# A change to a kernel

A Trainium2 kernel in Tile for eight cores. Each change is traced through the code before it is run; then its result is given, and at the end why.

## The inputs

From the reference program:

~~~python
D_MODEL = 2048
BATCH = 1
SEQ = 512
DEPTH = 2
N_EVEN = (DEPTH + 1) // 2
N_ODD = DEPTH // 2
W_A = D_MODEL // 2
W_B = D_MODEL // 2
HEAD_DIM = 64
CONV_A = 3
CONV_B = 31
W_C = D_MODEL
POOL_WINDOWS = (2, 4, 8, 16)
N_POOL_GROUPS = len(POOL_WINDOWS)
G_C = W_C // N_POOL_GROUPS
EVEN_IN = 4 * W_A + 3 * W_B
ODD_IN = 2 * W_C
EPS = 1e-6
kernel_name = "hybrid_shortconv_conformer_pool_sandwich"
_drawn_inputs = setup_float32
def setup_float32(seed: int = 0) -> dict:
    key = jax.random.key(0)
    ks = jax.random.split(key, 24)
    f32 = jnp.float32
    def nrm(k, shape, scale):
        return jax.random.normal(k, shape, f32) * scale
    def gain(k, shape):
        return 1.0 + 0.05 * jax.random.normal(k, shape, f32)
    return {
        "x": jax.random.normal(ks[0], (BATCH, SEQ, D_MODEL), f32),
        "e_norm_pre": gain(ks[1], (N_EVEN, D_MODEL)),
        "e_norm_post": gain(ks[2], (N_EVEN, D_MODEL)),
        "e_w_in": nrm(ks[3], (N_EVEN, D_MODEL, EVEN_IN), D_MODEL ** -0.5),
        "e_a_conv": nrm(ks[4], (N_EVEN, CONV_A, W_A), CONV_A ** -0.5),
        "e_b_conv": nrm(ks[5], (N_EVEN, CONV_B, W_B), CONV_B ** -0.5),
        "e_b_conv_bias": nrm(ks[6], (N_EVEN, W_B), 0.02),
        "e_b_ln_g": gain(ks[7], (N_EVEN, W_B)),
        "e_b_ln_b": nrm(ks[8], (N_EVEN, W_B), 0.02),
        "e_w_out": nrm(ks[9], (N_EVEN, W_A + W_B, D_MODEL), (W_A + W_B) ** -0.5),
        "o_norm_pre": gain(ks[10], (N_ODD, D_MODEL)),
        "o_norm_post": gain(ks[11], (N_ODD, D_MODEL)),
        "o_w_in": nrm(ks[12], (N_ODD, D_MODEL, ODD_IN), D_MODEL ** -0.5),
        "o_c_w": nrm(ks[13], (N_ODD, N_POOL_GROUPS, G_C, G_C), G_C ** -0.5),
        "o_c_b": nrm(ks[14], (N_ODD, N_POOL_GROUPS, G_C), 0.02),
        "o_c_scale": gain(ks[15], (N_ODD, W_C)),
        "o_w_out": nrm(ks[16], (N_ODD, W_C, D_MODEL), W_C ** -0.5),
    }
def setup_float32(seed=0):
    import zlib
    import numpy as np
    out = dict(_drawn_inputs(seed))
    spreads = {}
    factors = {'e_b_conv_bias': 3.101, 'e_b_ln_b': 6.75}
    for name, (base, spread) in spreads.items():
        noise = np.random.default_rng([zlib.crc32(name.encode()), seed]).standard_normal(out[name].shape)
        drawn = base * np.exp(spread * noise) if base else spread * noise
        out[name] = __import__('jax').numpy.asarray(drawn.astype(out[name].dtype))
    for name, factor in factors.items():
        out[name] = (out[name] * factor).astype(out[name].dtype)
    return out
def setup_inputs():
    return {k: jnp.asarray(v).astype(jnp.bfloat16) for k, v in setup_float32(0).items()}
~~~

## The kernel

This version passes the check below. Lines that stand in the diff are not repeated here, as marked.

~~~python
# ... lines 1 to 6 stand in the diff
ALL = ("core_a", "core_b", "hbm")
EPS = 1e-6
D = 2048
WB = 1024
def input_shard_spec():
    return {
        "e_norm_post": (None, ALL),
        "e_a_conv": (None, None, ALL),
        "e_b_conv": (None, None, ALL),
        "e_b_conv_bias": (None, ALL),
        "e_b_ln_g": (None, ALL),
        "e_b_ln_b": (None, ALL),
        "e_w_out": (None, None, ALL),
        "o_norm_pre": (None, ALL),
        "o_norm_post": (None, ALL),
        "o_c_w": (None, ("core_a", "core_b"), None, "hbm"),
        "o_c_b": (None, ("core_a", "core_b"), "hbm"),
# ... lines 24 to 29 stand in the diff
    f32 = mybir.dt.float32
    i32 = mybir.dt.int32
# ... lines 32 to 38 stand in the diff
    with (
        tc.tile_pool(name="sb", bufs=1) as P,
        tc.tile_pool(name="wk", bufs=2) as W,
        tc.tile_pool(name="pacc", bufs=4, space=PSUM) as PA,
        tc.tile_pool(name="ptr", bufs=2, space=PSUM) as PT,
        tc.tile_pool(name="pms", bufs=2, space=PSUM) as PM,
    ):
        xt = P.tile([64, 2048], bf, name="xt")
        hT = [P.tile([128, 8, 16, 32], bf, name=f"hT{h}") for h in range(2)]
        w0 = [P.tile([128, 16, 128], bf, name=f"w0_{b}") for b in range(7)]
        wo0 = P.tile([128, 16, 256], bf, name="wo0")
        w1 = [P.tile([128, 16, 256], bf, name=f"w1_{b}") for b in range(2)]
        cw = P.tile([128, 4, 256], bf, name="cw")
        wo1 = P.tile([128, 16, 256], bf, name="wo1")
        xo = P.tile([128, 4, 256], bf, name="xo")
        gp0 = P.tile([128, 256], bf, name="gp0")
        gp1 = P.tile([128, 256], bf, name="gp1")
        g0r = P.tile([16, 128], bf, name="g0r")
# ... lines 57 to 69 stand in the diff
        xv = x[0].rearrange("(t p) d -> p t d", p=128)
        wv = ins["e_w_in"][0].rearrange("(k p) (b n) -> p k b n", p=128, b=7)
        AX_, AB_, AC_, AZ_, BV_, BG_, BZ_ = range(7)
        dma = nc.sync.dma_start
        dma(out=xt[0:32], in_=x[0][bass.ds(pid * 32, 32), :])
        dma(out=xt[32:64], in_=x[0][bass.ds(pid * 32 + 256, 32), :])
        dma(out=g0r[:], in_=ins["e_norm_pre"][0].rearrange("(k p) -> k p", p=128))
        def load_w0(b, k0, k1):
            return dma(out=w0[b][:, k0:k1], in_=wv[:, k0:k1, b, bass.ds(pid * 128, 128)])
        load_w0(BG_, 0, 8)
        load_w0(BG_, 8, 16)
        held = [load_w0(BV_, 0, 8)]
        rows = {}
        nrow = 0
        nc.vector.memset(prm[:], 0.0)
        for name, ap in (
            ("bconv", ins["e_b_conv"][0]),
            ("bbias", ins["e_b_conv_bias"][:, :]),
            ("aconv", ins["e_a_conv"][0]),
            ("lng", ins["e_b_ln_g"][:, :]),
            ("lnb", ins["e_b_ln_b"][:, :]),
            ("g1", ins["o_norm_pre"][0].rearrange("(k p) -> k p", p=128)),
            ("cb", ins["o_c_b"][0, 0].rearrange("(k p) -> k p", p=128)),
            ("cs", ins["o_c_scale"][0].rearrange("(k p) -> k p", p=128)),
        ):
            n = ap.shape[0]
            rows[name] = nrow
            dma(out=prm[nrow : nrow + n, :], in_=ap)
# ... lines 98 to 104 stand in the diff
        dma(out=gp1[:], in_=ins["o_norm_post"][0].partition_broadcast(128))
        wo0v = ins["e_w_out"][0].rearrange("(k p) n -> p k n", p=128)
        w1v = ins["o_w_in"][0].rearrange("(k p) (b n) -> p k b n", p=128, b=2)
        wo1v = ins["o_w_out"][0].rearrange("(k p) n -> p k n", p=128)
        for k0 in (8, 0):
            paced.append(dma(out=wo0[:, k0 : k0 + 8], in_=wo0v[:, k0 : k0 + 8]))
        for b in range(2):
            for k0 in (0, 8):
# ... lines 113 to 119 stand in the diff
            after(paced[i], paced[i - 2])
        ident = P.tile([128, 128], bf, name="ident")
        ones = P.tile([128, 128], bf, name="ones")
        mhalf = P.tile([128, 2], f32, name="mhalf")
        nc.vector.memset(ones[:], 1.0)
        nc.vector.memset(mhalf[:], -0.5)
        nc.gpsimd.affine_select(
# ... lines 127 to 150 stand in the diff
        hx = [P.tile([128, 16, 32], bf, name=f"hx{h}") for h in range(2)]
        def xnorm():
            pp = PM.tile([128, 512], f32, name="pm")
            nc.tensor.matmul(pp[:, 0:16], lhsT=g0r[:], rhs=ident[0:16, 0:16], start=True, stop=True)
            nc.vector.tensor_copy(g0c[:], pp[:, 0:16])
            ss = P.tile([64, 2], f32, name="ss")
            junk = P.tile([64, 2, 1024], bf, name="junk")
            nc.scalar.activation(junk[:, 0], xt[:, 0:1024], AF.Square, scale=D ** -0.5, accum_out=ss[:, 0:1])
            nc.vector.tensor_tensor_reduce(
                out=junk[:, 1], in0=xt[:, 1024:2048], in1=xt[:, 1024:2048], op0=ALU.mult, op1=ALU.add,
                scale=1.0 / D, scalar=0.0, accum_out=ss[:, 1:2],
            )
            ms = P.tile([64, 1], f32, name="ms")
            nc.vector.scalar_tensor_tensor(
                out=ms[:], in0=ss[:, 0:1], scalar=EPS, in1=ss[:, 1:2], op0=ALU.add, op1=ALU.add
            )
            r = P.tile([64, 1], f32, name="r0")
            pw(r[:], ms[:])
            dr = P.tile([64, 64], bf, name="dr")
            nc.vector.tensor_scalar(out=dr[:], in0=ident[0:64, 0:64], scalar1=r[:, 0:1], scalar2=None, op0=ALU.mult)
            ps = [PT.tile([128, 8, 64], f32, name="pT") for _ in range(2)]
            for k in range(16):
                nc.tensor.matmul(
                    ps[k // 8][:, k % 8], lhsT=xt[:, k * 128 : k * 128 + 128], rhs=dr[:], start=True, stop=True
                )
            for h in range(2):
                for i in range(2):
                    last = nc.vector.tensor_tensor(
                        out=hx[h][:, 8 * i : 8 * i + 8], in0=ps[i][:, :, 32 * h : 32 * h + 32],
                        in1=g0c[:, 8 * i : 8 * i + 8].unsqueeze(2).to_broadcast([128, 8, 32]), op=ALU.mult,
                    )
                cc.remote_dma_broadcast_einops(
                    hT[h][:].rearrange("p r k t -> p r (k t)"), hx[h][:].rearrange("p k t -> p (k t)"),
                    remote_sem=sem(), repeat="R p f -> S p R f",
                )
                cc.wait_inc(S[-1], 16, acquire=[hT[h][:]])
            after(gate, last)
        pc = P.tile([128, 64], f32, name="pc")
        def params():
            pp = PM.tile([128, 512], f32, name="pm")
            nc.tensor.matmul(pp[:, 0:64], lhsT=prm[:], rhs=ident[0:64, 0:64], start=True, stop=True)
            nc.scalar.copy(pc[:], pp[:, 0:64])
        def col(name, i=0):
            c = rows[name] + i
            return pc[:, c : c + 1]
        dgB = [P.tile([128, 128], bf, name=f"dgB{j}") for j in range(31)]
        dgA = [P.tile([128, 128], bf, name=f"dgA{j}") for j in range(3)]
        def diags():
            for j in range(31):
                nc.vector.tensor_scalar(
                    out=dgB[j][:], in0=ident[:], scalar1=col("bconv", j), scalar2=0.5, op0=ALU.mult, op1=ALU.mult
                )
            for j in range(3):
                nc.vector.tensor_scalar(
                    out=dgA[j][:], in0=ident[:], scalar1=col("aconv", j), scalar2=None, op0=ALU.mult
                )
        yst = [P.tile([128, 4], f32, name=f"yst{q}") for q in range(4)]
        def xstat():
            for q in range(4):
                jk = W.tile([128, 256], bf, name="jk")
                nc.scalar.activation(jk[:], xo[:, q], AF.Square, scale=D ** -0.5, accum_out=yst[q][:, 3:4])
        glu = P.tile([128, 30 + 512], bf, name="glu")
# ... lines 213 to 225 stand in the diff
        def convB(h):
            ps = PA.tile([128, 512], f32, name="acc")
            for j in range(31):
                nc.tensor.matmul(
                    ps[:, 0:256], lhsT=dgB[j][:], rhs=glu[:, 256 * h + j : 256 * h + j + 256],
                    start=(j == 0), stop=(j == 30),
                )
            sq = P.tile([128, 256], bf, name="sq", bufs=2)
            nc.scalar.activation(cbt[h][:], ps[:, 0:256], AF.Identity, bias=col("bbias"))
            nc.scalar.activation(sq[:], ps[:, 0:256], AF.Square, bias=col("bbias"))
            return sq
        def lnstat(h, sq):
            pst = PM.tile([128, 512], f32, name="pm")
            for tt in range(2):
                sl = slice(tt * 128, tt * 128 + 128)
                nc.tensor.matmul(pst[:, tt : tt + 1], lhsT=cbt[h][:, sl], rhs=ones[:, 0:1], start=True, stop=True)
# ... lines 242 to 249 stand in the diff
            nc.vector.tensor_reduce(out=dst, in_=src.rearrange("p r f -> p f r"), axis=AX.X, op=ALU.add)
        def lnscal(h):
            sm = W.tile([128, 4], f32, name="lsm")
            sum8(sm[:], lnr[h][:])
            mu = W.tile([128, 2], f32, name="lmu")
            nc.vector.tensor_scalar(out=mu[:], in0=sm[:, 0:2], scalar1=1.0 / WB, scalar2=None, op0=ALU.mult)
            ex = W.tile([128, 2], f32, name="lex")
            nc.vector.tensor_scalar(
                out=ex[:], in0=sm[:, 2:4], scalar1=1.0 / WB, scalar2=EPS, op0=ALU.mult, op1=ALU.add
            )
            m2 = W.tile([128, 2], f32, name="lm2")
            nc.vector.tensor_tensor(out=m2[:], in0=mu[:], in1=mu[:], op=ALU.mult)
            var = W.tile([128, 2], f32, name="lvar")
            nc.vector.tensor_tensor(out=var[:], in0=ex[:], in1=m2[:], op=ALU.subtract)
            nc.vector.tensor_scalar(out=var[:], in0=var[:], scalar1=EPS, scalar2=None, op0=ALU.max)
            a = W.tile([128, 2], f32, name="la")
            pw(a[:], var[:])
            b = W.tile([128, 2], f32, name="lb")
            nc.vector.scalar_tensor_tensor(
                out=b[:], in0=mu[:], scalar=-1.0, in1=a[:], op0=ALU.mult, op1=ALU.mult
            )
            dg = P.tile([128, 2, 2, 128], bf, name="ldg", bufs=2)
            for tt in range(2):
                for i, s in enumerate((a, b)):
                    nc.vector.tensor_scalar(
                        out=dg[:, i, tt], in0=ident[:], scalar1=s[:, tt : tt + 1], scalar2=None, op0=ALU.mult
                    )
            return dg
        def lnapply(h, dg, sbz):
            pb = PM.tile([128, 512], f32, name="pm")
            for i in range(2):
                nc.tensor.matmul(
                    pb[:, i * 256 : i * 256 + 256], lhsT=ones[:], rhs=dg[:, i].rearrange("p t f -> p (t f)"),
                    start=True, stop=True,
                )
            t1 = P.tile([128, 256], f32, name="lt1", bufs=2)
            nc.vector.tensor_tensor(out=t1[:], in0=cbt[h][:], in1=pb[:, 0:256], op=ALU.mult)
            nc.vector.tensor_tensor(out=t1[:], in0=t1[:], in1=pb[:, 256:512], op=ALU.add)
            sy = P.tile([128, 256], bf, name="lsy", bufs=2)
            nc.scalar.activation(sy[:], t1[:], AF.Silu, scale=col("lng"), bias=col("lnb"))
            ub = P.tile([128, 256], bf, name="ub", bufs=2)
            nc.vector.tensor_tensor(out=ub[:], in0=sy[:], in1=sbz[:], op=ALU.mult)
            cc.remote_dma_broadcast_einops(uB[h][:], ub[:], remote_sem=sem(), repeat="R p f -> S p R f")
            cc.wait_inc(S[-1], 16, acquire=[uB[h][:]])
        def mm0(h, b):
            ps = PA.tile([128, 512], f32, name="acc")
            for k in range(16):
                nc.tensor.matmul(
                    ps[:, 0:256].rearrange("p (r t) -> p r t", r=8), lhsT=w0[b][:, k], rhs=hT[h][:, :, k],
                    start=(k == 0), stop=(k == 15),
                )
            return ps
        def silu_of(ps, name):
            t = P.tile([128, 256], bf, name=name, bufs=2)
            nc.scalar.activation(t[:], ps[:, 0:256], AF.Silu)
            return t
        saz = {}
        axs = {}
        def ax(h):
            ps = mm0(h, AX_)
            axs[h] = P.tile([128, 256], bf, name="axs", bufs=2)
            nc.scalar.copy(axs[h][:], ps[:, 0:256])
        def ac(h):
            ps = mm0(h, AC_)
            nc.vector.tensor_tensor(
                out=acx[:, 2 + 256 * h : 258 + 256 * h], in0=ps[:, 0:256], in1=axs[h][:], op=ALU.mult
# ... lines 316 to 354 stand in the diff
                scale=2.0 / D, scalar=0.0, accum_out=st[:, 1:2],
            )
            jk3 = W.tile([128, 256], bf, name="jk3")
            nc.scalar.activation(jk3[:], yg[:], AF.Square, scale=D ** -0.5, accum_out=st[:, 2:3])
# ... lines 359 to 376 stand in the diff
            )
            b = W.tile([128, 1], f32, name="yb")
            nc.vector.scalar_tensor_tensor(
# ... lines 380 to 477 stand in the diff
                )
            jk = W.tile([128, 256], bf, name="jk")
            nc.scalar.activation(jk[:], ps[:, 0:256], AF.Square, scale=D ** -0.5, accum_out=st[:, 0:1])
# ... lines 481 to 562 stand in the diff
~~~

## The check

Each version is built for the chip and then run in the instruction-level simulator with its race detector on. The run must end, and the outputs must be finite and agree with the reference within bounds. A version can fail by a data race, a semaphore race, a deadlock, NaN or inf, wrong values, a read of memory that it has not written, or a refusal by the build. The simulator fills memory that was never written with NaN and refuses most reads of bytes that still belong to an earlier tile. Tile gives a tile its slot at its first write; tiles of one tag take their slots in the order in which the code first writes them, while other ready work may be reordered; a deadlock over slots is found when the kernel is built.

## Change 1, to the kernel above

~~~diff
--- before.py
+++ after.py
@@ -1,6 +1,10 @@
 import contextlib
+import ml_dtypes
+import numpy as np
 from concourse import mybir
 import concourse.bass as bass
+from concourse.libnrt import PhysicalAddress
+from concourse.replica_groups import get_dma_mask_from_physical, logical_to_physical_core_id
 AF = mybir.ActivationFunctionType
 ALU = mybir.AluOpType
 AX = mybir.AxisListType
@@ -24,6 +28,16 @@
         "o_c_scale": (None, ALL),
         "o_w_out": (None, None, ALL),
     }
+def pool_bands():
+    i, o = np.arange(128)[:, None], np.arange(128)[None, :]
+    out = np.zeros((4, 128, 3, 128), np.float32)
+    for g in range(4):
+        w = 2 << g
+        inside = ((i <= o) & (o - i < w)).astype(np.float32)
+        out[g, :, 0] = inside / w - (i == o)
+        out[g, :, 1] = (o - (i - 128) < w).astype(np.float32) / w
+        out[g, :, 2] = inside / np.minimum(o + 1, w) - (i == o)
+    return out.astype(ml_dtypes.bfloat16)
 def kernel(tc, ins, outs):
     nc = tc.nc
     bf = mybir.dt.bfloat16
@@ -32,7 +46,7 @@
     x, out = ins["x"], outs[0]
     pid = nc.partition_id()
     PSUM = bass.MemoryType.PSUM
-    PE = mybir.EngineType.PE
+    ET = mybir.EngineType
     SYNC = mybir.DependencyInfo(mybir.DependencyClass.Sync, mybir.DependencyReason.DATA)
     def after(inst, other):
         tc.add_manual_dep(inst.ins, other.ins.name, SYNC, reason="pace")
@@ -57,13 +71,14 @@
         prm = P.tile([64, 128], bf, name="prm")
         uA = [P.tile([128, 8, 256], bf, name=f"uA{h}") for h in range(2)]
         uB = [P.tile([128, 8, 256], bf, name=f"uB{h}") for h in range(2)]
-        h1 = [P.tile([128, 2, 8, 2, 128], bf, name=f"h1_{h}") for h in range(2)]
-        pl = [P.tile([128, 8, 2, 256], bf, name=f"pl{h}") for h in range(2)]
+        h1 = [P.tile([128, 8, 2, 128], bf, name=f"h1_{q}") for q in range(4)]
+        pp = [P.tile([128, 2, 128], bf, name=f"pp{q}") for q in range(4)]
+        band = P.tile([128, 3, 128], bf, name="band")
         u1 = [
             hT[q // 2].rearrange("p r k t -> p (r k t)").rearrange("p (q r c t) -> p q r c t", q=2, r=8, c=2)[:, q % 2]
             for q in range(4)
         ]
-        orx = [pl[q // 2].rearrange("p r c f -> p (r c f)").rearrange("p (q r f) -> p q r f", q=2, r=8)[:, q % 2] for q in range(4)]
+        orx = [P.tile([128, 8, 256], bf, name=f"orx{q}") for q in range(4)]
         lnr = [P.tile([128, 8, 4], f32, name=f"lnr{h}") for h in range(2)]
         ysr = [P.tile([128, 8, 4], f32, name=f"ysr{q}") for q in range(4)]
         zsr = [P.tile([128, 8, 1], f32, name=f"zsr{q}") for q in range(4)]
@@ -98,7 +113,7 @@
             nrow += n
         gate = load_w0(BV_, 8, 16)
         paced = [gate]
-        for b in (AX_, AC_, AZ_, AB_, BZ_):
+        for b in (AX_, BZ_, AC_, AZ_, AB_):
             paced.append(load_w0(b, 0, 16))
         paced.append(dma(out=xo[:], in_=xv[:, :, bass.ds(pid * 256, 256)]))
         dma(out=gp0[:], in_=ins["e_norm_post"][0].partition_broadcast(128))
@@ -113,7 +128,11 @@
                 paced.append(
                     dma(out=w1[b][:, k0 : k0 + 8], in_=w1v[:, k0 : k0 + 8, b, bass.ds(pid * 256, 256)])
                 )
-        paced.append(dma(out=cw[:], in_=ins["o_c_w"][0, 0].rearrange("(k p) n -> p k n", p=128)))
+        cwv = ins["o_c_w"][0, 0].rearrange("(j k p) n -> p j k n", p=128, j=2)
+        for j in range(2):
+            paced.append(dma(out=cw[:, 2 * j : 2 * j + 2], in_=cwv[:, bass.ds((pid + j) % 2, 1)]))
+        bands = nc.inline_tensor(pool_bands(), name="pool_bands")
+        paced.append(dma(out=band[:], in_=bands[bass.ds(pid // 2, 1)]))
         for k0 in (0, 8):
             paced.append(dma(out=wo1[:, k0 : k0 + 8], in_=wo1v[:, k0 : k0 + 8]))
         for i in range(2, len(paced)):
@@ -127,24 +146,6 @@
             out=ident[:], in_=ones[:], pattern=[[-1, 128]], compare_op=ALU.is_equal,
             fill=0.0, base=0, channel_multiplier=1,
         )
-        wtab = P.tile([128, 8], f32, name="wtab")
-        for g in range(4):
-            nc.vector.memset(wtab[:, 2 * g : 2 * g + 2], float(2 << g))
-        win = P.tile([128, 5], f32, name="win")
-        posr = P.tile([128, 15], f32, name="posr")
-        for s in range(15):
-            nc.vector.memset(posr[:, s : s + 1], 1.0 / (s + 1))
-        corr = P.tile([128, 15], f32, name="corr")
-        def window():
-            nc.vector.tensor_copy(win[:, 0:1], wtab[:, bass.ds(pid, 1)])
-            nc.vector.reciprocal(win[:, 1:2], win[:, 0:1])
-            for j in range(3):
-                nc.vector.tensor_scalar(
-                    out=win[:, 2 + j : 3 + j], in0=win[:, 0:1], scalar1=float(4 << j), scalar2=None, op0=ALU.is_ge
-                )
-            nc.vector.tensor_scalar(
-                out=corr[:], in0=posr[:], scalar1=win[:, 0:1], scalar2=1.0, op0=ALU.mult, op1=ALU.max
-            )
         def pw(dst, src):
             nc.gpsimd.tensor_tensor(out=dst, in0=src, in1=mhalf[0 : src.shape[0], 0 : src.shape[1]], op=ALU.pow)
         g0c = P.tile([128, 16], f32, name="g0c")
@@ -213,13 +214,15 @@
         acx = P.tile([128, 2 + 512], bf, name="acx")
         nc.vector.memset(glu[:, 0:30], 0.0)
         nc.vector.memset(acx[:, 0:2], 0.0)
-        def gv(h):
+        ths = {}
+        def gat(h):
             pg = mm0(h, BG_)
-            th = P.tile([128, 256], bf, name=f"th{h}")
-            nc.scalar.activation(th[:], pg[:, 0:256], AF.Tanh, scale=0.5)
+            ths[h] = P.tile([128, 256], bf, name=f"th{h}")
+            nc.scalar.activation(ths[h][:], pg[:, 0:256], AF.Tanh, scale=0.5)
+        def val(h):
             pv = mm0(h, BV_)
             nc.vector.scalar_tensor_tensor(
-                out=glu[:, 30 + 256 * h : 286 + 256 * h], in0=th[:], scalar=1.0, in1=pv[:, 0:256],
+                out=glu[:, 30 + 256 * h : 286 + 256 * h], in0=ths[h][:], scalar=1.0, in1=pv[:, 0:256],
                 op0=ALU.add, op1=ALU.mult,
             )
         cbt = [P.tile([128, 256], bf, name=f"cb{h}") for h in range(2)]
@@ -242,8 +245,6 @@
                 nc.tensor.matmul(pst[:, 2 + tt : 3 + tt], lhsT=sq[:, sl], rhs=ones[:, 0:1], start=True, stop=True)
             st = W.tile([128, 4], f32, name="lst")
             nc.vector.tensor_copy(st[:], pst[:, 0:4])
-            return st
-        def lnsend(h, st):
             cc.remote_dma_broadcast_einops(lnr[h][:], st[:], remote_sem=sem(), repeat="R p f -> S p R f")
             cc.wait_inc(S[-1], 16, acquire=[lnr[h][:]])
         def sum8(dst, src):
@@ -316,39 +317,45 @@
             )
         def az(h):
             saz[h] = silu_of(mm0(h, AZ_), "saz")
-        def ab(h):
+        czs = {}
+        def aconv(h):
             pca = PA.tile([128, 512], f32, name="acc")
             for j in range(3):
                 nc.tensor.matmul(
                     pca[:, 0:256], lhsT=dgA[j][:], rhs=acx[:, 256 * h + j : 256 * h + j + 256],
                     start=(j == 0), stop=(j == 2),
                 )
-            cz = P.tile([128, 256], bf, name="cz", bufs=2)
-            nc.vector.tensor_tensor(out=cz[:], in0=pca[:, 0:256], in1=saz[h][:], op=ALU.mult)
-            ps = mm0(h, AB_)
+            czs[h] = P.tile([128, 256], bf, name="cz", bufs=2)
+            nc.vector.tensor_tensor(out=czs[h][:], in0=pca[:, 0:256], in1=saz[h][:], op=ALU.mult)
+        def ab(h, ps):
             ua = P.tile([128, 256], bf, name="ua", bufs=2)
-            nc.vector.tensor_tensor(out=ua[:], in0=ps[:, 0:256], in1=cz[:], op=ALU.mult)
+            nc.vector.tensor_tensor(out=ua[:], in0=ps[:, 0:256], in1=czs[h][:], op=ALU.mult)
             cc.remote_dma_broadcast_einops(uA[h][:], ua[:], remote_sem=sem(), repeat="R p f -> S p R f")
             cc.wait_inc(S[-1], 16, acquire=[uA[h][:]])
         def bz(h):
             return silu_of(mm0(h, BZ_), "sbz")
         ygt = {}
-        def l0out(q, a_first=False):
+        lps = {}
+        def l0mm(q, ks):
             h, tt = q // 2, q % 2
-            ps = PA.tile([128, 512], f32, name="acc")
-            order = list(range(16)) if a_first else list(range(8, 16)) + list(range(8))
-            for i, k in enumerate(order):
+            if q not in lps:
+                lps[q] = PA.tile([128, 512], f32, name="acc")
+            for k in ks:
                 src = uA[h][:, k] if k < 8 else uB[h][:, k - 8]
                 nc.tensor.matmul(
-                    ps[:, 0:256], lhsT=src[:, tt * 128 : tt * 128 + 128], rhs=wo0[:, k],
-                    start=(i == 0), stop=(i == 15),
-                )
+                    lps[q][:, 0:256], lhsT=src[:, tt * 128 : tt * 128 + 128], rhs=wo0[:, k],
+                    start=(k == 8), stop=(k == 7),
+                )
+        B_ROWS, A_ROWS = range(8, 16), range(8)
+        def l0st1(q):
+            ps = lps[q]
             yg = P.tile([128, 256], bf, name=f"yg{q}")
             ygt[q] = yg
-            st = yst[q]
+            nc.vector.tensor_tensor(out=yg[:], in0=ps[:, 0:256], in1=gp0[:], op=ALU.mult)
             jk = W.tile([128, 256], bf, name="jk")
-            nc.vector.tensor_tensor(out=yg[:], in0=ps[:, 0:256], in1=gp0[:], op=ALU.mult)
-            nc.scalar.activation(jk[:], ps[:, 0:256], AF.Square, scale=D ** -0.5, accum_out=st[:, 0:1])
+            nc.scalar.activation(jk[:], ps[:, 0:256], AF.Square, scale=D ** -0.5, accum_out=yst[q][:, 0:1])
+        def l0st2(q):
+            st, yg = yst[q], ygt[q]
             jk2 = W.tile([128, 256], bf, name="jk2")
             nc.vector.tensor_tensor_reduce(
                 out=jk2[:], in0=yg[:], in1=xo[:, q], op0=ALU.mult, op1=ALU.add,
@@ -359,18 +366,17 @@
             cc.remote_dma_broadcast_einops(ysr[q][:], st[:], remote_sem=sem(), repeat="R p f -> S p R f")
             cc.wait_inc(S[-1], 16, acquire=[ysr[q][:]])
         x1 = [P.tile([128, 256], f32, name=f"x1_{q}") for q in range(4)]
-        vb = P.tile([128, 2, 16 + 512], f32, name="vb")
-        nc.vector.memset(vb[:, :, 0:16], 0.0)
-        own = P.tile([128, 2, 2, 256], bf, name="own")
-        def h1make(q):
-            h, qq = q // 2, q % 2
-            yg = ygt[q]
-            sm = W.tile([128, 4], f32, name="ysm")
+        vn = [P.tile([128, 256], bf, name=f"vn{q}") for q in range(4)]
+        r1s, sms, r2s = {}, {}, {}
+        def h1a(q):
+            sm = sms[q] = P.tile([128, 4], f32, name=f"ysm{q}")
             sum8(sm[:], ysr[q][:])
             ms = W.tile([128, 1], f32, name="yms")
             nc.vector.tensor_scalar(out=ms[:], in0=sm[:, 0:1], scalar1=EPS, scalar2=None, op0=ALU.add)
-            r1 = W.tile([128, 1], f32, name="yr1")
-            pw(r1[:], ms[:])
+            r1s[q] = P.tile([128, 1], f32, name=f"yr1_{q}")
+            pw(r1s[q][:], ms[:])
+        def h1b(q):
+            sm, r1 = sms[q], r1s[q]
             a = W.tile([128, 1], f32, name="ya")
             nc.vector.scalar_tensor_tensor(
                 out=a[:], in0=sm[:, 2:3], scalar=r1[:, 0:1], in1=sm[:, 1:2], op0=ALU.mult, op1=ALU.add
@@ -380,98 +386,104 @@
                 out=b[:], in0=a[:], scalar=r1[:, 0:1], in1=sm[:, 3:4], op0=ALU.mult, op1=ALU.add
             )
             nc.vector.tensor_scalar(out=b[:], in0=b[:], scalar1=0.0, scalar2=EPS, op0=ALU.max, op1=ALU.add)
-            r2 = W.tile([128, 1], f32, name="yr2")
-            pw(r2[:], b[:])
+            r2s[q] = P.tile([128, 1], f32, name=f"yr2_{q}")
+            pw(r2s[q][:], b[:])
+        hps = {}
+        def h1c(q):
+            yg = ygt[q]
             dg = W.tile([128, 2, 128], bf, name="ydg")
-            nc.scalar.mul(dg[:, 0], ident[:], r2[:, 0:1])
+            nc.scalar.mul(dg[:, 0], ident[:], r2s[q][:, 0:1])
             nc.vector.tensor_scalar(
-                out=dg[:, 1], in0=ident[:], scalar1=r1[:, 0:1], scalar2=r2[:, 0:1], op0=ALU.mult, op1=ALU.mult
-            )
-            ps = PT.tile([128, 8, 64], f32, name="pT").rearrange("p a b -> p (a b)")
+                out=dg[:, 1], in0=ident[:], scalar1=r1s[q][:, 0:1], scalar2=r2s[q][:, 0:1],
+                op0=ALU.mult, op1=ALU.mult,
+            )
+            ps = hps[q] = PT.tile([128, 8, 64], f32, name="pT").rearrange("p a b -> p (a b)")
             for c in range(2):
                 o = ps[:, c * 128 : c * 128 + 128]
                 cs = slice(c * 128, c * 128 + 128)
                 nc.tensor.matmul(o, lhsT=xo[:, q, cs], rhs=dg[:, 0], start=True, stop=False)
                 nc.tensor.matmul(o, lhsT=yg[:, cs], rhs=dg[:, 1], start=False, stop=True)
+        def h1d(q):
+            h, qq = q // 2, q % 2
+            ps = hps[q]
             hs = W.tile([128, 2, 128], bf, name="hs")
             nc.scalar.mul(hs[:, 0], ps[:, 0:128], col("g1", 0))
             nc.vector.tensor_scalar(out=hs[:, 1], in0=ps[:, 128:256], scalar1=col("g1", 1), scalar2=None, op0=ALU.mult)
-            cc.remote_dma_broadcast_einops(h1[h][:, qq], hs[:], remote_sem=sem(), repeat="R p c f -> S p R c f")
-            cc.wait_inc(S[-1], 16, acquire=[h1[h][:, qq]])
+            cc.remote_dma_broadcast_einops(h1[q][:], hs[:], remote_sem=sem(), repeat="R p c f -> S p R c f")
+            cc.wait_inc(S[-1], 16, acquire=[h1[q][:]])
+        def h1e(q):
             nc.vector.scalar_tensor_tensor(
-                out=x1[q][:], in0=yg[:], scalar=r1[:, 0:1], in1=xo[:, q], op0=ALU.mult, op1=ALU.add
-            )
-        def mm1(h, b, c, qs, o):
-            n = len(qs)
+                out=x1[q][:], in0=ygt[q][:], scalar=r1s[q][:, 0:1], in1=xo[:, q], op0=ALU.mult, op1=ALU.add
+            )
+        def vmm(q):
+            ps = PA.tile([128, 512], f32, name="acc")
             for k in range(16):
                 nc.tensor.matmul(
-                    o.rearrange("p (q t) -> p q t", q=n), lhsT=w1[b][:, k, c * 128 : c * 128 + 128],
-                    rhs=h1[h][:, qs[0] : qs[0] + n, k // 2, k % 2], start=(k == 0), stop=(k == 15),
-                )
-        def vmm(h, qs):
-            n = 128 * len(qs)
-            lo = 16 + 256 * h + 128 * qs[0]
+                    ps[:, 0:256], lhsT=h1[q][:, k // 2, k % 2], rhs=w1[0][:, k], start=(k == 0), stop=(k == 15)
+                )
+            nc.scalar.copy(vn[q][:], ps[:, 0:256])
+        pds = {}
+        def p2p(dst_of, src, s, target_of, engines=(ET.Pool,)):
+            for arm in tc.SwitchCoreId(list(engines), n=128):
+                r = arm.logical % 8
+                phys = logical_to_physical_core_id(arm.logical - r + target_of(r))
+                pa = PhysicalAddress.from_phys(phys)
+                mask = get_dma_mask_from_physical(arm.pa.phys, phys)
+                cc.remote_dma(
+                    dst_of(r), src, remote_sem=s, pid=pa.pnc, routing_id=pa.rid, dma_engine_mask=mask
+                )
+                yield r, mask
+        def pool(q):
+            ps = PM.tile([128, 512], f32, name="pm")
             for c in range(2):
-                ps = PA.tile([128, 512], f32, name="acc")
-                mm1(h, 0, c, qs, ps[:, 0:n])
-                nc.scalar.copy(vb[:, c, lo : lo + n], ps[:, 0:n])
-        def pool(h):
-            v = lambda lo, n: vb[:, :, 16 + 256 * h + lo : 16 + 256 * h + lo + n]
-            s = P.tile([128, 2, 272], f32, name="s2")
-            q = P.tile([128, 2, 272], f32, name="s4")
-            nc.vector.tensor_tensor(out=s[:, :, 2:272], in0=v(-14, 270), in1=v(-15, 270), op=ALU.add)
-            for j, (a, b, lo) in enumerate(((s, q, 4), (q, s, 8), (s, q, 16))):
-                d = 2 << j
-                nc.vector.scalar_tensor_tensor(
-                    out=b[:, :, lo:272], in0=a[:, :, lo - d : 272 - d], scalar=win[:, 2 + j : 3 + j],
-                    in1=a[:, :, lo:272], op0=ALU.mult, op1=ALU.add,
-                )
-            if h == 0:
-                for c in range(2):
-                    nc.vector.tensor_tensor(out=q[:, c, 16:31], in0=q[:, c, 16:31], in1=corr[:], op=ALU.mult)
-            pd = P.tile([128, 2, 256], bf, name="pd", bufs=2)
-            nc.vector.scalar_tensor_tensor(
-                out=pd[:], in0=q[:, :, 16:272], scalar=win[:, 1:2], in1=v(0, 256), op0=ALU.mult, op1=ALU.subtract
-            )
-            cc.remote_dma_broadcast_einops(pl[h][:], pd[:], remote_sem=sem(), repeat="R p c f -> S p R c f")
-            cc.wait_inc(S[-1], 16, acquire=[pl[h][:]])
+                o = ps[:, c * 128 : c * 128 + 128]
+                cs = slice(c * 128, c * 128 + 128)
+                nc.tensor.matmul(o, lhsT=vn[q][:, cs], rhs=band[:, 2 if q == 0 else 0], start=True, stop=(q == 0))
+                if q:
+                    nc.tensor.matmul(o, lhsT=vn[q - 1][:, cs], rhs=band[:, 1], start=False, stop=True)
+            pd = pds[q] = P.tile([128, 2, 128], bf, name=f"pd{q}")
+            nc.vector.tensor_copy(pd[:].rearrange("p c f -> p (c f)"), ps[:, 0:256])
+            s = sem()
+            for r, mask in p2p(lambda r: pp[q][:], pd[:], s, lambda r: r ^ 1):
+                cc.wait_inc(s, mask.bit_count(), acquire=[pp[q][:]])
         zst = {}
-        def zside(h):
-            zs = P.tile([128, 2, 256], bf, name=f"zs{h}")
-            zst[h] = zs
+        def zmm(q):
+            zs = zst[q] = P.tile([128, 2, 128], bf, name=f"zs{q}")
+            ps = PA.tile([128, 512], f32, name="acc")
             for c in range(2):
-                ps = PA.tile([128, 512], f32, name="acc")
-                mm1(h, 1, c, (0, 1), ps[:, 0:256])
-                nc.scalar.activation(zs[:, c], ps[:, 0:256], AF.Silu)
+                for k in range(16):
+                    nc.tensor.matmul(
+                        ps[:, c * 128 : c * 128 + 128], lhsT=w1[1][:, k, c * 128 : c * 128 + 128],
+                        rhs=h1[q][:, k // 2, k % 2], start=(k == 0), stop=(k == 15),
+                    )
+            nc.scalar.activation(zs[:].rearrange("p c f -> p (c f)"), ps[:, 0:256], AF.Silu)
+            for c in range(2):
                 nc.vector.tensor_scalar(
                     out=zs[:, c], in0=zs[:, c], scalar1=col("cs", c), scalar2=None, op0=ALU.mult
                 )
-        def gown(h):
-            nc.vector.tensor_copy(
-                own[:].rearrange("p r c f -> p (r c f)"),
-                pl[h][:].rearrange("p r c f -> p (r c f)")[:, bass.ds((pid // 2) * 1024, 1024)],
-            )
         def gmm(q):
-            h, qq = q // 2, q % 2
-            sl = slice(qq * 128, qq * 128 + 128)
-            us = P.tile([128, 2, 128], bf, name="us", bufs=2)
+            us = P.tile([128, 2, 128], bf, name=f"us{q}")
             ps = PM.tile([128, 512], f32, name="pm")
             for c in range(2):
                 o = ps[:, c * 128 : c * 128 + 128]
                 for k in range(4):
+                    src = pds[q] if k < 2 else pp[q]
                     nc.tensor.matmul(
-                        o, lhsT=cw[:, k, c * 128 : c * 128 + 128], rhs=own[:, k // 2, k % 2, sl],
+                        o, lhsT=cw[:, k, c * 128 : c * 128 + 128], rhs=src[:, k % 2],
                         start=(k == 0), stop=(k == 3),
                     )
+            for c in range(2):
                 nc.vector.scalar_tensor_tensor(
-                    out=us[:, c], in0=o, scalar=col("cb", c), in1=zst[h][:, c, sl], op0=ALU.add, op1=ALU.mult
+                    out=us[:, c], in0=ps[:, c * 128 : c * 128 + 128], scalar=col("cb", c), in1=zst[q][:, c],
+                    op0=ALU.add, op1=ALU.mult,
                 )
             cc.remote_dma_broadcast_einops(u1[q][:], us[:], remote_sem=sem(), repeat="R p c f -> S p R c f")
             cc.wait_inc(S[-1], 16, acquire=[u1[q][:]])
+        y1g = {}
         def l1out(q):
             ps = PA.tile([128, 512], f32, name="acc")
             st = W.tile([128, 1], f32, name="zst")
-            yg = P.tile([128, 256], f32, name="y1g", bufs=2)
+            yg = y1g[q] = P.tile([128, 256], f32, name=f"y1g{q}")
             for k in range(16):
                 nc.tensor.matmul(
                     ps[:, 0:256], lhsT=u1[q][:, k // 2, k % 2], rhs=wo1[:, k], start=(k == 0), stop=(k == 15)
@@ -481,82 +493,120 @@
             nc.vector.tensor_tensor(out=yg[:], in0=ps[:, 0:256], in1=gp1[:], op=ALU.mult)
             cc.remote_dma_broadcast_einops(zsr[q][:], st[:], remote_sem=sem(), repeat="R p f -> S p R f")
             cc.wait_inc(S[-1], 16, acquire=[zsr[q][:]])
-            return yg
-        def l1fin(q, yg):
+        def l1fin(q):
             sm = W.tile([128, 1], f32, name="zsm")
             sum8(sm[:], zsr[q][:])
             nc.vector.tensor_scalar(out=sm[:], in0=sm[:], scalar1=EPS, scalar2=None, op0=ALU.add)
             r = W.tile([128, 1], f32, name="zr")
             pw(r[:], sm[:])
-            o = P.tile([128, 256], bf, name="o", bufs=2)
+            o = P.tile([128, 256], bf, name=f"o{q}")
             nc.vector.scalar_tensor_tensor(
-                out=o[:], in0=yg[:], scalar=r[:, 0:1], in1=x1[q][:], op0=ALU.mult, op1=ALU.add
-            )
-            cc.remote_dma_broadcast_einops(orx[q][:], o[:], remote_sem=sem(), repeat="R p f -> S p R f")
-            cc.wait_inc(S[-1], 16, acquire=[orx[q][:]])
-            dma(out=out[0, q * 128 : q * 128 + 128, :].rearrange("p (r f) -> p r f", r=8), in_=orx[q][:])
+                out=o[:], in0=y1g[q][:], scalar=r[:, 0:1], in1=x1[q][:], op0=ALU.mult, op1=ALU.add
+            )
+            s = sem()
+            total = 4 * 16 + 4 * 8
+            for rank, mask in p2p(lambda r: orx[q][:, r], o[:], s, lambda r: 0, (ET.Pool, ET.SP)):
+                assert mask.bit_count() == (16 if rank < 4 else 8)
+                if rank == 0:
+                    cc.wait_inc(s, total, acquire=[orx[q][:]])
+                    dma(out=out[0, q * 128 : q * 128 + 128, :].rearrange("p (r f) -> p r f", r=8), in_=orx[q][:])
         S = []
         with tc.collective(
             replica_groups=[list(range(8))],
-            shared_outs=[t[:] for g in (hT, uA, uB, h1, pl, lnr, ysr, zsr) for t in g],
-            sems=30,
+            shared_outs=[t[:] for g in (hT, uA, uB, h1, pp, orx, lnr, ysr, zsr) for t in g],
+            sems=32,
         ) as cc:
             pool_sems = list(cc.sems)
             def sem():
                 S.append(pool_sems[len(S)])
                 return S[-1]
-            with tc.manual_schedule(engines={PE}):
+            with tc.manual_schedule(engines={ET.PE, ET.DVE, ET.Activation, ET.Pool}):
                 xnorm()
                 params()
                 diags()
-                gv(0)
+                gat(0)
+                val(0)
+                gat(1)
                 sq = convB(0)
-                lnsend(0, lnstat(0, sq))
+                val(1)
+                lnstat(0, sq)
                 ax(0)
-                window()
-                gv(1)
+                sq = convB(1)
                 dg0 = lnscal(0)
+                sbz0 = bz(0)
+                lnstat(1, sq)
+                lnapply(0, dg0, sbz0)
                 ac(0)
                 az(0)
-                ab(0)
-                sbz0 = bz(0)
-                lnapply(0, dg0, sbz0)
+                xstat()
+                dg1 = lnscal(1)
+                aconv(0)
+                ab(0, mm0(0, AB_))
+                sbz1 = bz(1)
+                lnapply(1, dg1, sbz1)
                 ax(1)
                 ac(1)
-                sq = convB(1)
-                lnsend(1, lnstat(1, sq))
-                xstat()
-                l0out(0)
-                l0out(1)
-                dg1 = lnscal(1)
+                l0mm(0, B_ROWS)
+                l0mm(0, A_ROWS)
+                l0st1(0)
+                l0st2(0)
                 az(1)
-                ab(1)
-                h1make(0)
-                h1make(1)
-                sbz1 = bz(1)
-                lnapply(1, dg1, sbz1)
-                vmm(0, (0, 1))
+                aconv(1)
+                ps = mm0(1, AB_)
+                h1a(0)
+                h1b(0)
+                ab(1, ps)
+                l0mm(1, B_ROWS)
+                l0mm(1, A_ROWS)
+                l0st1(1)
+                h1c(0)
+                h1d(0)
+                l0st2(1)
+                l0mm(2, B_ROWS)
+                l0mm(3, B_ROWS)
+                l0mm(2, A_ROWS)
+                h1a(1)
+                l0st1(2)
+                h1b(1)
+                l0mm(3, A_ROWS)
+                l0st2(2)
+                h1c(1)
+                h1d(1)
+                l0st1(3)
+                l0st2(3)
+                h1e(0)
+                vmm(0)
+                h1a(2)
+                h1b(2)
                 pool(0)
-                l0out(2, True)
-                l0out(3, True)
-                zside(0)
-                h1make(2)
-                gown(0)
+                h1a(3)
+                h1c(2)
+                h1d(2)
+                h1b(3)
+                zmm(0)
+                h1c(3)
+                h1d(3)
+                vmm(1)
+                pool(1)
+                h1e(1)
+                zmm(1)
                 gmm(0)
-                h1make(3)
                 gmm(1)
-                vmm(1, (0,))
-                vmm(1, (1,))
-                pool(1)
-                zside(1)
-                gown(1)
+                h1e(2)
+                h1e(3)
+                vmm(2)
+                pool(2)
+                vmm(3)
+                pool(3)
+                zmm(2)
+                zmm(3)
                 gmm(2)
                 gmm(3)
-                yg = l1out(0)
-                l1fin(0, yg)
-                yg = l1out(1)
-                l1fin(1, yg)
-                yg = l1out(2)
-                l1fin(2, yg)
-                yg = l1out(3)
-                l1fin(3, yg)
+                l1out(0)
+                l1out(1)
+                l1fin(0)
+                l1out(2)
+                l1fin(1)
+                l1out(3)
+                l1fin(2)
+                l1fin(3)
~~~

### Trace

1. The hunks, in order.
- Imports, and `pool_bands()`: a numpy table (4,128,3,128) in bf16.
- `PE` becomes `ET = mybir.EngineType`.
- `h1` becomes four [128,8,2,128] tiles. `pl` goes. `pp` (four [128,2,128]), `band` and four separate `orx` tiles arrive.
- The paced loads become AX, BZ, AC, AZ, AB. `cw` loads in two halves and `band` loads from an inline tensor.
- `wtab`, `win`, `posr`, `corr` and `window` go.
- `gv` splits into `gat`/`val`, `lnsend` folds into `lnstat`, `ab` splits off `aconv`, `l0out` becomes `l0mm`/`l0st1`/`l0st2`, and `h1make` becomes `h1a` to `h1e`.
- `vmm` yields tokens on partitions, `pool` becomes band matmuls plus a pair exchange through `p2p`, and `zmm` and `gmm` work per quarter.
- `l1fin` sends only to rank 0, which alone stores `out`.
- Semaphores go from 30 to 32. Manual schedule covers PE, DVE, Activation and Pool, with a new call order.

2. Removed names. `PE` was used only in `manual_schedule(engines={PE})`, now `ET.PE`. `win`, `corr`, `vb`, `own` and `pl` have no remaining reader. `pp` is also a local in `xnorm` and `params`, where `pp = PM.tile(...)` makes it local. `pool` and `gmm` never assign `pp`, so they see the list.

3. Band values. Core pid uses `bands[pid // 2]`, so w = 2<<(pid//2), the same window that `wtab[:, pid]` gave. For q=0, column o sums i in (o-w, o] divided by min(o+1, w), minus the token itself. For q=1..3, slot 0 sums the current tile over w and slot 1 takes i with o+128-i < w from `vn[q - 1]`. With w=16 and o=0, slot 1 takes i=113..127, fifteen tokens, and slot 0 adds one: sixteen. The values 1/w and 1/w-1 are exact in bf16. The old formula is reproduced up to rounding of `vn`.

4. Layouts. `vmm` has lhsT [128 in, 128 tokens] and rhs `w1[0][:, k]` [128,256], so the output is [tokens, 256 channels]. `pool` has lhsT `vn[q][:, cs]` and the band as rhs, so the output is [channels, tokens]. `gmm` contracts channels: k=0,1 with `pds[q]`, k=2,3 with `pp[q]`. `cw[:, 2j:2j+2]` holds rows of half (pid+j)%2; j=0 is the core's own half. For pid 5, j=0 loads half 1 and j=1 half 0, and the partner 5^1=4 holds half 0. This agrees with the shard spec, where `hbm` is the least axis, and with the removed `(pid // 2) * 1024` slice.

5. DMA shapes: does the unit dimension matter? `cw[:, 2*j:2*j+2]` is [128,2,256] against [128,1,2,256], and `band[:]` is [128,3,128] against [1,128,3,128]. Element counts match (65536, 49152) and so does element order. Whether the builder drops unit dimensions is not shown by these lines; the Trainium skill does not say. It stays a small risk.

6. PSUM slots. `acc` has 4, `pT` 2, `pm` 2, one bank each: eight. The only `acc` tiles that live long: `ps = mm0(1, AB_)` is held across `h1a(0)`, `h1b(0)` and read in `ab(1, ps)`, with no new `acc` tile between. `lps[2]` and `lps[3]` are open together, at most two, and are read in `l0st1(2)` and `l0st1(3)` before `vmm(0)` opens another. Each `hps[q]` is read by `h1d(q)` before two later `pT` tiles. No slot waits on an instruction later in the code.

7. PSUM groups. `l0mm` starts at k=8 and stops at k=7, with B rows always called before A rows: 16 matmuls per group. `l0mm(2, B)`, `l0mm(3, B)`, `l0mm(2, A)` interleave, but in different tiles, thus banks. `zmm`, `pool` and `gmm` put two groups in one bank, c=0 finished before c=1 starts. The Trainium skill's PSUM page says that a starting matmul clears bits and not data, so c=0 survives and is never accumulated again.

8. Manual order on four engines: does any consumer stand before its producer?
- `gat(1)` precedes `val(1)`. `convB(0)` reads glu columns 0..285, written by the memset and `val(0)`. `convB(1)` reads 256..541, after `val(1)`.
- `ac(0)`, `az(0)` precede `aconv(0)`; `ac(1)`, `az(1)` precede `aconv(1)`.
- `xstat` fills column 3 of `yst` before any `l0st2`, `l0st1` fills column 0, and `l0st2` fills 1 and 2 before sending.
- `h1a(1)` follows `l0st2(1)`, `h1a(2)` follows `l0st2(2)`, and `h1a(3)` follows `l0st2(3)`.
- `vmm(q)` follows `h1d(q)`; `pool(1)` has `vn[0]`; `gmm(q)` follows `pool(q)` and `zmm(q)`. `h1e(3)` precedes every `l1fin`.

All dependencies point backwards, and every core issues a send before the matching wait, so even with waits blocking Pool there is no cycle between cores.

9. Loads against the order. `gate` waits for `last` in `xnorm`, which needs `xt` and `g0r`, issued earlier. The `prm` rows for `params` are also issued before `gate`. The paced order AX, BZ, AC, AZ, AB matches the first uses `ax(0)`, `bz(0)`, `ac(0)`, `az(0)`, `ab(0)`. No cycle.

10. Semaphores. Calls to `sem()`: xnorm 2, lnstat 2, lnapply 2, ab 2, l0st2 4, h1d 4, pool 4, gmm 4, l1out 4, l1fin 4: 32, equal to `sems=32`. In `pool` the s is taken once outside the arms, so all cores agree on it. Each s serves one send and has at most one wait on a core.

11. Pair counts. A core waits for `mask.bit_count()` of its own mask towards r^1, while the increments come from the partner's mask. Cores r and r^1 are a pair; an equal count both ways is plausible but no line prints it. For `l1fin` the assertion pins 16 for ranks 0..3 and 8 for 4..7, and the sum 4*16+4*8=96 equals `total`. Only rank 0 waits, and all eight ranks send, itself included.

12. Is a remote write able to land on bytes still read? `u1[q]` lies on `hT[q // 2]`. A sender of `u1[2]` needs `h1[2]` from all cores; each core sends that only after `ysr[2]`, after its `uA[1]` was sent, which reads the PSUM result of its final `mm0(1, ...)`. The Trainium skill's tensor-engine page states that matmuls complete in program order, so all reads of `hT[1]` are over. The same chain through `uA[0]` covers `hT[0]`. `pp` and `orx` are fresh tiles with one write each, and the `h1` tiles are fresh too.

13. Source reuse. A pair send gives the sender no receive of its own to wait on. `pd{q}` and `o{q}` are named per quarter and written once each: closed. `us{q}` and `y1g{q}` are also single-use.

14. Operand legality. `ab`, `aconv`, `val` and `gmm` each take one PSUM input and one SBUF tensor; column scalars are SBUF. Pool touches only `pw` operands, which are in SBUF, and sends. Moving widths are at most 256.

15. The output. Formerly every core stored `out`; now only rank 0 does. The shard spec lists inputs only, so whether the other cores' copies are compared is not shown. All 2048 columns of each row arrive at rank 0 as eight 256-wide blocks `orx[q][:, r]`, so its copy is complete.

16. Weighing. No printed line gives a certain fault. The riskiest new access is rank 0's read of `orx[q]` after one-sided sends, closed by `cc.wait_inc(s, total, acquire=[orx[q][:]])` with 96 matching the asserted masks. Residual risks: the unit-dimension DMAs (build refusal), the unprinted pair symmetry (hang), and the single-core store. The forecast is a pass.

Verdict before the run: it passes the check (chance of passing: 77 in 100).

### Result

The version passed the check.

## Why change 1 passed

A near version read memory that it had not written, or went out of bounds:

~~~text
concourse.bass_interp.WorkerFailure: Worker process crashed during simulation: 2 (exit code 1), 3 (exit code 1), 4 (exit code 1), 5 (exit code 1), 6 (exit code 1), 7 (exit code 1), 8 (exit code 1)
Worker 2 raised RuntimeError: Attempt to read data for sbuf tensor orx0_149 (id: 39) accessed memory that's uninitialized
(The other workers' errors are in this exception's `raised`, and on stderr.)
~~~

From that version to this one:

~~~diff
--- before.py
+++ after.py
@@ -424,6 +424,6 @@
             nc.scalar.copy(vn[q][:], ps[:, 0:256])
         pds = {}
-        def p2p(dst_of, src, s, target_of):
-            for arm in tc.SwitchCoreId([ET.Pool], n=128):
+        def p2p(dst_of, src, s, target_of, engines=(ET.Pool,)):
+            for arm in tc.SwitchCoreId(list(engines), n=128):
                 r = arm.logical % 8
                 phys = logical_to_physical_core_id(arm.logical - r + target_of(r))
@@ -506,9 +506,9 @@
             s = sem()
             total = 4 * 16 + 4 * 8
-            for rank, mask in p2p(lambda r: orx[q][:, r], o[:], s, lambda r: 0):
+            for rank, mask in p2p(lambda r: orx[q][:, r], o[:], s, lambda r: 0, (ET.Pool, ET.SP)):
                 assert mask.bit_count() == (16 if rank < 4 else 8)
                 if rank == 0:
                     cc.wait_inc(s, total, acquire=[orx[q][:]])
-            dma(out=out[0, q * 128 : q * 128 + 128, :].rearrange("p (r f) -> p r f", r=8), in_=orx[q][:])
+                    dma(out=out[0, q * 128 : q * 128 + 128, :].rearrange("p (r f) -> p r f", r=8), in_=orx[q][:])
         S = []
         with tc.collective(
~~~

The place that could most easily have broken is the store of `orx[q]`. `p2p(lambda r: orx[q][:, r], o[:], s, lambda r: 0, ...)` sends all eight blocks to rank 0, so on ranks 1 to 7 nothing ever writes `orx`.

What keeps it right is that the `dma(out=out[0, ...], in_=orx[q][:])` stands inside `if rank == 0:`, and that the switch includes `ET.SP`, the engine on which `dma = nc.sync.dma_start` issues. On rank 0 that read waits for `cc.wait_inc(s, total, acquire=[orx[q][:]])`, with 4*16 + 4*8 = 96 counts. The `wait_inc` here executes nothing itself; later accesses to the `acquire=` buffers wait.

In the near version the same `dma` stood after the loop and the switch had `ET.Pool` alone, so every core ran the store. The message reports an uninitialized read of `orx0_149` by worker 2 and crashes of workers 2 to 8. Those seven workers are likely ranks 1 to 7, with worker 1, rank 0, missing from the list.

The deciding rule comes from the check and the message: a DMA's read of SBUF memory never written is refused. The lines that route the writes come from the code.

On a chip. No chip run of this version is shown, and a pass in the simulator leaves that open.

The trace in hindsight. The forecast was right. Steps 11 and 15 decided it with the 96 counts and "now only rank 0 does", but step 15 never says that `orx` is unwritten on the other seven ranks, which is the real hazard.

Step 3: "up to rounding of `vn`" is false; slot 2 also rounds 1/min(o+1, w), for example 1/3 at o=2 with w=4.
Step 12: "one write each" is false for `orx`; on rank 0 `orx[q]` takes eight block writes, and on the other seven ranks none.
Step 13: "no receive of its own to wait on" is false for the pair; each core announces its partner's write with `acquire=[pp[q][:]]`.
Step 14: "Pool touches only `pw` operands" is false; `nc.gpsimd.affine_select` writes `ident`, also in SBUF.

Steps 5, 11 and 15 left guesses open: the unit-dimension loads, equal pair masks, the single-core store. The pass settles them for this check.

To carry over. When a broadcast to all cores becomes a send to one rank, check that every read of the destination is confined to that rank, and that the engine issuing the read is among the engines of the switch.
